# A change to a kernel

A Trainium2 kernel in raw Bass. Each change is traced through the code before it is run; then its result is given, and at the end why.

## The inputs

From the reference program:

~~~python
D_MODEL = 1024
BATCH = 1
SEQ = 256
DEPTH = 1
CHUNK = 64
EPS = 1e-6
GDN_HEADS = 8
GDN_DK = 128
GDN_DV = 128
GDN_QK = GDN_HEADS * GDN_DK
GDN_V = GDN_HEADS * GDN_DV
CONV_W = 4
RWKV_HEAD = 64
RWKV_WIDTH = D_MODEL
RWKV_HEADS = RWKV_WIDTH // RWKV_HEAD
DECAY_LORA = 64
AAA_LORA = 64
GATE_LORA = 128
RWKV_GN_EPS = 64e-5
GDN_QKV_COLS = 2 * GDN_QK + GDN_V
RWKV_COLS = 3 * RWKV_WIDTH + DECAY_LORA + AAA_LORA + GATE_LORA
IN_WIDTHS = (GDN_QKV_COLS, GDN_V, GDN_HEADS, GDN_HEADS, RWKV_COLS, D_MODEL, D_MODEL)
N_IN_COLS = GDN_QKV_COLS + GDN_V + 2 * GDN_HEADS + RWKV_COLS + 2 * D_MODEL
N_EXPERTS = 32
TOP_K = 4
D_FF = D_MODEL
SWIGLU_ALPHA = 1.702
SWIGLU_LIMIT = 7.0
MOE_BLOCK = 128
kernel_name = "hybrid_gdn_rwkv7_moe_block"
_drawn_inputs = setup_inputs
def setup_inputs(seed: int = 0) -> dict:
    key = jax.random.key(seed)
    ks = jax.random.split(key, 32)
    f32 = jnp.float32
    L, D = DEPTH, D_MODEL
    nrm = lambda k, shape, s: jax.random.normal(k, shape, f32) * s
    dt = jnp.exp(jax.random.uniform(ks[4], (L, GDN_HEADS), f32, math.log(1e-3), math.log(1e-1)))
    w0_base = jnp.linspace(-6.0, -1.0, RWKV_WIDTH, dtype=f32)
    return {
        "x": nrm(ks[0], (BATCH, SEQ, D), 1.0),
        "norm_mix": 1.0 + nrm(ks[1], (L, D), 0.1),
        "w_in": nrm(ks[2], (L, D, N_IN_COLS), D ** -0.5),
        "gdn_conv": nrm(ks[3], (L, CONV_W, GDN_QKV_COLS), CONV_W ** -0.5),
        "gdn_A_log": jnp.log(jax.random.uniform(ks[5], (L, GDN_HEADS), f32, 1.0, 16.0)),
        "gdn_dt_bias": dt + jnp.log(-jnp.expm1(-dt)),
        "gdn_norm": 1.0 + nrm(ks[6], (L, GDN_DV), 0.1),
        "rwkv_mu": jax.random.uniform(ks[7], (L, RWKV_COLS), f32),
        "rwkv_w0": w0_base + nrm(ks[8], (L, RWKV_WIDTH), 0.1),
        "rwkv_w2": nrm(ks[9], (L, DECAY_LORA, RWKV_WIDTH), 0.1),
        "rwkv_a0": nrm(ks[10], (L, RWKV_WIDTH), 0.1),
        "rwkv_a2": nrm(ks[11], (L, AAA_LORA, RWKV_WIDTH), AAA_LORA ** -0.5),
        "rwkv_g2": nrm(ks[12], (L, GATE_LORA, RWKV_WIDTH), GATE_LORA ** -0.5),
        "rwkv_k_k": 0.85 + nrm(ks[13], (L, RWKV_WIDTH), 0.05),
        "rwkv_k_a": 1.0 + nrm(ks[14], (L, RWKV_WIDTH), 0.05),
        "rwkv_r_k": nrm(ks[15], (L, RWKV_HEADS, RWKV_HEAD), 0.1),
        "rwkv_ln_w": 1.0 + nrm(ks[16], (L, RWKV_WIDTH), 0.1),
        "rwkv_ln_b": nrm(ks[17], (L, RWKV_WIDTH), 0.02),
        "proj_a": nrm(ks[18], (L, GDN_V, D), GDN_V ** -0.5),
        "proj_b": nrm(ks[19], (L, RWKV_WIDTH, D), RWKV_WIDTH ** -0.5),
        "w_out": nrm(ks[20], (L, D, D), D ** -0.5),
        "norm_ffn": 1.0 + nrm(ks[21], (L, D), 0.1),
        "router_w": nrm(ks[22], (L, D, N_EXPERTS), D ** -0.5),
        "router_b": nrm(ks[23], (L, N_EXPERTS), 0.01),
        "w_gate_up": nrm(ks[24], (L, N_EXPERTS, D, 2 * D_FF), D ** -0.5),
        "b_gate_up": nrm(ks[25], (L, N_EXPERTS, 2 * D_FF), 0.02),
        "w_down": nrm(ks[26], (L, N_EXPERTS, D_FF, D), D_FF ** -0.5),
        "b_down": nrm(ks[27], (L, N_EXPERTS, D), 0.02),
        "norm_final": 1.0 + nrm(ks[28], (D,), 0.1),
    }
def setup_inputs(seed=0):
    import zlib
    import numpy as np
    out = dict(_drawn_inputs(seed))
    spreads = {}
    factors = {'b_gate_up': 5.396, 'b_down': 6.261}
    for name, (base, spread) in spreads.items():
        noise = np.random.default_rng([zlib.crc32(name.encode()), seed]).standard_normal(out[name].shape)
        drawn = base * np.exp(spread * noise) if base else spread * noise
        out[name] = __import__('jax').numpy.asarray(drawn.astype(out[name].dtype))
    for name, factor in factors.items():
        out[name] = (out[name] * factor).astype(out[name].dtype)
    return out
~~~

## The kernel

This version passes the check below. Parts that the changes do not touch are left out, as marked.

~~~python
from contextlib import ExitStack
from math import exp
import numpy as np
import concourse.bass as bass
from concourse import mybir
F32 = mybir.dt.float32
I32 = mybir.dt.int32
U32 = mybir.dt.uint32
U8 = mybir.dt.uint8
ALU = mybir.AluOpType
ACT = mybir.ActivationFunctionType
AX = mybir.AxisListType
P = 128
T = 256
NT = T // P
D = 1024
KT = D // P
HEADS = 8
# ... lines 19 to 23 left out
DECAY = exp(-0.5)
# ... lines 25 to 32 stand in the diff
(P_MU, P_A0, P_KK, P_KA, P_RK, P_LNW, P_LNB, P_NF, P_GN) = (PB + r for r in (0, 26, 34, 42, 50, 58, 66, 74, 82))
ROWS_B = 83
def shape_constants(slots=SLOTS):
# ... lines 36 to 42 left out
    c[:, K_INC:K_INC + P] = incl
    c[:, K_STR:K_STR + P] = strict
# ... lines 45 to 50 stand in the diff
    c[:, K_COL + 8:K_COL + 16] = [b * slots if b * slots < T else 1e9 for b in range(8)]
# ... lines 52 to 57 left out
def hybrid_block(nc, A, slots=SLOTS):
    ctx = ExitStack()
    with ctx:
# ... lines 61 to 63 left out
        def S(name):
            if name not in sems:
                sems[name] = ctx.enter_context(nc.semaphore(name))
            return sems[name]
        cst = sb("cst", [P, K_N])
        msk = sb("msk", [P, (LEVELS - 1) * 2 * P], U8)
        lvl = sb("lvl", [P, 2 * P], U8)
        par = sb("par", [P, 2 * P])
        omm = sb("omm", [P, 26])
        omka = sb("omka", [P, 8])
        small = sb("small", [P, 256])
        lora = sb("lora", [P, 2, T])
        x = sb("x", [P, NT, D])
        ring = sb("ring", [P, 6 * 2048])
        scr = sb("scr", [P, 6 * 2048])
        arena = sb("arena", [P, 11 * 2048])
        passes = sb("passes", [1, 1], I32)
        ps = ctx.enter_context(nc.psum_tensor("ps", [P, 8, 512], F32))
        rows = scr[0:8, 10240:10240 + 6 * T].rearrange("p (w t) -> p w t", w=6)
        R = [arena[:, 2048 * r:2048 * (r + 1)] for r in range(11)]
        W3 = [r.rearrange("p (m t) -> p m t", m=8) for r in R]
        W4 = [r.rearrange("p (c m t) -> p c m t", c=2, m=8) for r in R]
        def C(k, n=P, rows_=P):
            return cst[0:rows_, k:k + n]
        ident, ones, blk = C(K_ID), C(K_ONE), C(K_BLK)
# ... lines 89 to 94 stand in the diff
        hT = W3[0]
        KQ = arena[:, 2048:6144].rearrange("p (h c w t) -> p h c w t", h=8, c=2, w=2)
        AR = arena[:, 2048:6144].rearrange("p (m c w t) -> p m c w t", m=8, c=2, w=2)
# ... lines 98 to 104 stand in the diff
        En = scr[:, 2064:4112].rearrange("p (m c t) -> p m c t", m=8, c=2)
        AA, T1, SQ = (scr[:, 4112 + 2048 * n:6160 + 2048 * n] for n in range(3))
        LS = ring[:, 4096:8192]
        ss, rstd = small[:, 0:2], small[:, 2:4]
        cc, ncc = small[:, 8:24], small[:, 24:40]
        dsc = small[:, 40:48]
        alog, dtb, negA = small[0:8, 56:57], small[0:8, 57:58], small[0:8, 58:59]
        tb = small[:, 64:128].rearrange("p (w c h) -> p w c h", w=4, c=2)
# ... lines 113 to 150 left out
        def _(sp):
# ... lines 152 to 158 left out
            for name, n in (("rwkv_mu", 26), ("rwkv_a0", 8), ("rwkv_k_k", 8), ("rwkv_k_a", 8), ("rwkv_r_k", 8),
                            ("rwkv_ln_w", 8), ("rwkv_ln_b", 8), ("norm_ffn", 8), ("gdn_norm", 1)):
                src = A[name].rearrange("l h n -> l (h n)") if name == "rwkv_r_k" else A[name]
# ... lines 162 to 223 left out
        def _(pe):
            mm, tr = nc.tensor.matmul, nc.tensor.transpose
# ... lines 226 to 260 left out
            pe.wait_ge(S("act_first"), 38)
# ... lines 262 to 270 stand in the diff
            ins.then_inc(S("tb_ready"), 1)
            pe.wait_ge(S("conv_done"), 12)
            for w in range(4):
# ... lines 274 to 281 stand in the diff
                    pe.wait_ge(S("head_done"), h - 1)
                mm(ps[:, b, :], cst[0:8, K_SEL + P * h:K_SEL + P * (h + 1)], rows[0:8, 0:2, :].rearrange("h w t -> h (w t)"), start=True, stop=True)
                for c in range(NT):
# ... lines 285 to 349 left out
            for h in range(HEADS):
                b = (0, 1, 4, 5)[h // 2]
                o0, o1 = (ps[:, b, T * (h % 2) + P * c:T * (h % 2) + P * (c + 1)] for c in range(2))
                mm(o0, hs(U, h), MM[:, 2 * h, 1, :], start=True, stop=True)
                mm(o1, hs(S1, h), hs(QD, h), start=True, stop=False)
# ... lines 355 to 363 stand in the diff
            for u in range(4):
                c, n = u // 2, u % 2
# ... lines 366 to 413 stand in the diff
                YS, KB = R[9][:, 0:512], R[9][:, 1024:2048]
                SS = R[9][:, 512:768]
                U0, U1 = scr[:, 8192:8704], scr[:, 8704:9216]
# ... lines 417 to 448 left out
                for h in range(8):
# ... lines 450 to 455 left out
                    mm(o1, U1[:, 64 * h:64 * h + 64], MM[:, 2 * h + 1, 1, :], start=False, stop=False)
                    ins = mm(o1, SS[q, 64 * m:64 * m + 64], AR[q, 4 * hf + m, 1, 1, :], start=False, stop=True)
                ins.then_inc(S("rot_ready"), 1)
# ... lines 459 to 474 stand in the diff
                    pe.wait_ge(S("yb_ready"), 1)
                if u % 2 == 0:
                    pe.wait_ge(S(f"panel_in{(20 + q) % 3}"), (16 * 7, 16 * 9, 16 * 11, 16 * 8)[q])
                src = W3[5] if u < 4 else W3[10]
# ... lines 479 to 580 left out
        def _(act):
# ... lines 582 to 586 left out
            act.wait_ge(S("act_step"), 1)
            act.wait_ge(S("cst_in"), 16)
            af(rstd, ss, ACT.Sqrt, scale=1.0 / D, bias=col(0)).then_inc(S("ss_ready"), 1)
            act.wait_ge(S("mm_ready"), MM0 + 1)
            af(rows[0:8, 5, :], ps[0:8, 0, T:2 * T], ACT.Copy).then_inc(S("act_first"), 1)
            act.wait_ge(S("mm_ready"), MM0 + 2)
# ... lines 593 to 598 stand in the diff
                    b = (2 + u) % HB
                    act.wait_ge(S("mm_ready"), 18 * i + (MM0 + 3 + u))
                    if u < 6:
                        if u:
                            act.wait_ge(S("conv_done"), 6 * i + u)
                        for f in range(2):
                            ins = af(R[3][:, T * f:T * (f + 1)], ps[:, b, T * f:T * (f + 1)], ACT.Copy,
                                     scale=par[:, bass.ds(4 * i + (8 + 24 * 3 + 8 * j + 2 * half + f), 1)])
# ... lines 607 to 609 left out
                    elif u < 8:
                        if u == 6:
                            act.wait_ge(S("conv_done"), 6 * i + 6)
                        af(R[3][:, 1024 + 512 * half:1536 + 512 * half], ps[:, b, :], ACT.Sigmoid).then_inc(S("act_first"), 1)
                    elif u < 14:
                        for f in range(2):
                            t = 8 * (j - 4) + 2 * half + f
                            ins = af(R[4 + j][:, bass.ds(1024 * i + T * (2 * half + f), T)], ps[:, b, T * f:T * (f + 1)], ACT.Copy,
                                     scale=omm[:, bass.ds(4 * i + t, 1)])
# ... lines 619 to 655 stand in the diff
                        act.wait_ge(S("w_ready"), 4 * l + (24 * v + g + 1))
                        af(WS[:, 512 * g:512 * (g + 1)], ps[:, g, :], ACT.Copy).then_inc(S("w_copied"), 1)
                for g in range(4):
                    act.wait_ge(S("w_ready"), 24 * v + 4 * (LEVELS - 2) + g + 1)
                    af(WS[64:P, 512 * g:512 * (g + 1)].rearrange("p (u t) -> p u t", u=4)[:, :, 0:64],
                       ps[64:P, g, 0:T].rearrange("p (u t) -> p u t", u=4), ACT.Copy).then_inc(S("w_copied"), 1)
# ... lines 662 to 665 left out
            af(two(U[:, 0:1024]), ps[:, 0:2, :], ACT.Copy).then_inc(S("gu0_copied"), 1)
            act.wait_ge(S("gs1_ready"), 1)
            af(two(R[4][:, 1024:2048]), ps[:, 4:6, :], ACT.Copy).then_inc(S("gs1_copied"), 1)
            act.wait_ge(S("gu1_ready"), 1)
            af(two(U[:, 1024:2048]), ps[:, 2:4, :], ACT.Copy).then_inc(S("gu1_copied"), 1)
# ... lines 671 to 681 stand in the diff
            for m in range(8):
# ... lines 683 to 703 stand in the diff
                    if c == 0:
                        af(R[9][:, 0:512], ps[:, 0, :], ACT.Copy).then_inc(S("ry_copied"), 1)
# ... lines 706 to 710 left out
                    act.wait_ge(S("ru_ready"), 2 * hf + c + 1)
                    af(scr[:, 8192 + 512 * c:8704 + 512 * c], ps[:, (1, 6)[c], :], ACT.Copy, scale=-1.0).then_inc(S("ru_copied"), 1)
                act.wait_ge(S("rot_ready"), hf + 1)
                af(two(R[10][:, 1024 * hf:1024 * (hf + 1)]), ps[:, 2:4, :], ACT.Copy).then_inc(S("rot_read"), 1)
# ... lines 715 to 723 stand in the diff
            ins.then_inc(S("act_step"), 1)
            act.wait_ge(S("act_step"), 3)
            af(small[:, 130:132], small[:, 128:130], ACT.Sqrt, scale=1.0 / D, bias=col(0)).then_inc(S("ms2_ready"), 1)
# ... lines 727 to 745 left out
        def _(dve):
            V = nc.vector
            steps = [0]
            def then(ins):
                steps[0] += 1
                ins.then_inc(S("dve_step"), 1)
                dve.wait_ge(S("dve_step"), steps[0])
# ... lines 753 to 768 left out
            V.tensor_copy(msk[:, :], scr[:, 0:(LEVELS - 1) * 2 * P]).then_inc(S("msk_read"), 1)
            dve.wait_ge(S("act_first"), 1)
            V.tensor_copy(rows[0:8, 4, :], ps[0:8, 0, 0:T]).then_inc(S("dve_free"), 1)
            dve.wait_ge(S("act_first"), 2)
            for f in range(2):
# ... lines 774 to 779 stand in the diff
                    b = (2 + u) % HB
                    dve.wait_ge(S("act_first"), 18 * i + (u + 3))
# ... lines 782 to 799 left out
                    elif u < 8:
                        V.tensor_tensor(R[5][:, bass.ds(1024 * i + 512 * half, 512)], ps[:, b, :], R[3][:, 1024 + 512 * half:1536 + 512 * half],
                                        ALU.mult).then_inc(S("dve_free"), 1)
                    else:
                        for f in range(2):
                            out = R[4 + j][:, bass.ds(1024 * i + T * (2 * half + f) + 1, T - 1)]
                            ins = V.scalar_tensor_tensor(out=out, in0=ps[:, b, T * f:T * (f + 1) - 1],
# ... lines 807 to 845 stand in the diff
                then(V.tensor_tensor(ct(DI), ct(DM), both(incl), ALU.mult))
                prod = ps[:, b + 1, :].rearrange("p (c w t) -> p c w t", c=2, w=2)
# ... lines 848 to 857 stand in the diff
                    dve.wait_ge(S("t_ready"), 28 * v + g + 1)
                    V.copy_predicated(TI[:, 4 * g:4 * g + 4, :], mask(msk, 0), four(4 + 2 * (g % 2)))
                    V.copy_predicated(TT[:, 4 * g:4 * g + 4, :], mask(msk, 1), MM[:, 4 * g:4 * g + 4, 0, :]).then_inc(S("t_done"), 1)
                with dve.Fori(0, LEVELS - 2) as l:
# ... lines 862 to 864 left out
                    for g in range(4):
                        dve.wait_ge(S("t_ready"), 4 * l + (28 * v + g + 5))
                        dve.sem_inc(S("t_seen"), 1)
                        for w, t in enumerate((TI, TT)):
                            ins = V.copy_predicated(t[:, 4 * g:4 * g + 4, :], mask(lvl, w), four(4 + 2 * (g % 2) + w))
                        ins.then_inc(S("t_done"), 1)
# ... lines 871 to 877 stand in the diff
            two = lambda a: ps[:, a:a + 2, :].rearrange("p b (h t) -> p (b h) t", h=4)
# ... lines 879 to 888 left out
            for q in range(4):
# ... lines 890 to 899 stand in the diff
                dve.wait_ge(S("rg_ready"), q + 1)
                ins = V.tensor_scalar(cc[:, 4 * q:4 * q + 4], ps[:, (0, 1, 4, 5)[q], P // 2 - 1::P], DECAY, None, ALU.mult)
# ... lines 902 to 906 left out
            V.tensor_scalar(ncc, cc, -1.0, None, ALU.mult)
# ... lines 908 to 934 stand in the diff
                dve.wait_ge(S("rs_ready"), hf + 1)
                V.tensor_tensor(R[9][:, 512:768].rearrange("p (m v) -> p m v", m=4), ps[:, 4, 0:256].rearrange("p (m v) -> p m v", m=4),
                                dsc[:, 4 * hf:4 * hf + 4].unsqueeze(2).broadcast_to([P, 4, 64]), ALU.mult).then_inc(S("rs_copied"), 1)
            dve.wait_ge(S("rot_read"), 2)
            for q in range(4):
                o = R[10][:, 512 * q:512 * (q + 1)]
# ... lines 941 to 952 stand in the diff
# ... lines 953 to 1072 left out
        def _(pool):
            G = nc.gpsimd
            pool.wait_ge(S("got_ready"), 4)
# ... lines 1076 to 1094 stand in the diff
def kernel(**inputs):
# ... lines 1096 to 1111 left out
~~~

## The check

Each version is built for the chip and then run in the instruction-level simulator with its race detector on. The run must end, and the outputs must be finite and agree with the reference within bounds. A version can fail by a data race, a semaphore race, a deadlock, NaN or inf, wrong values, a read of memory that it has not written, or a refusal by the build. The simulator fills memory that was never written with NaN and refuses most reads of bytes that still belong to an earlier tile.

## Change 1, to the kernel above

~~~diff
--- before.py
+++ after.py
@@ -25,8 +25,8 @@
 GLU_ALPHA, GLU_LIMIT = 1.702, 7.0
 C_Q, C_K, C_V, C_Z, C_B, C_A = 0, 1024, 2048, 3072, 4096, 4104
 C_R, C_RK, C_RV, C_LORA, C_GA, C_GB = 4112, 5136, 6160, 7184, 7440, 8464
-K_ID, K_ONE, K_BLK, K_INC, K_STR, K_M4, K_SEL, K_IOTA, K_COL = 0, 128, 256, 384, 512, 640, 1152, 2176, 2304
-K_N = 2320
+K_ID, K_ONE, K_BLK, K_INC, K_STR, K_M4, K_SEL, K_IOTA, K_COL, K_UNI, K_DUO = 0, 128, 256, 384, 512, 640, 1152, 2176, 2304, 2320, 2336
+K_N = 2368
 LEVELS = 7
 ROWS_A = 8 + 4 * 24
 PB = 128
@@ -45,6 +45,10 @@
     c[:, K_M4:K_M4 + 4 * P] = np.concatenate([-strict, incl, strict, incl], 1)
     for h in range(HEADS):
         c[h, K_SEL + h * P:K_SEL + (h + 1) * P] = 1
+        for w in range(2):
+            c[64 + 2 * h + w, K_SEL + h * P + 64 * w:K_SEL + h * P + 64 * w + 64] = 1
+    c[:, K_UNI + 7] = 1
+    c[:64, K_DUO + 14] = c[64:, K_DUO + 15] = 1
     j = np.arange(P) % 64
     c[:, K_IOTA:K_IOTA + P] = np.where(j < slots, j, -1000)
     c[:, K_COL:K_COL + 8] = [EPS, P * EPS, GN_EPS, 1.0, 0, 0, 0, 0]
@@ -89,6 +93,12 @@
         incl, strict = C(K_INC), C(K_STR)
         def col(j):
             return cst[:, K_COL + j:K_COL + j + 1]
+        def uni(h):
+            return cst[:, K_UNI + 7 - h:K_UNI + 15 - h]
+        def duo(m):
+            return cst[:, K_DUO + 14 - 2 * m:K_DUO + 30 - 2 * m]
+        def spread(m, duos=False):
+            return cst[64:80, K_SEL + P * m:K_SEL + P * (m + 1)] if duos else cst[0:8, K_SEL + P * m:K_SEL + P * (m + 1)]
         def cols8(j, n=T, k=8):
             return par[:, j:j + k].unsqueeze(2).broadcast_to([P, k, n])
         panel = [ring[:, s * 4096:(s + 1) * 4096].rearrange("p (k c) -> p k c", k=KT) for s in range(3)]
@@ -98,7 +108,10 @@
         BK = arena[:, 6144:10240].rearrange("p (m c w t) -> p m c w t", m=8, c=2, w=2)
         MM = scr[:, 0:8192].rearrange("p (u w t) -> p u w t", u=16, w=4)
         TI = scr[:, 8192:10240].rearrange("p (u t) -> p u t", u=16)
-        TI2 = scr[:, 8192:9216]
+        TI2 = scr[:, 8192:10240]
+        GN2 = scr[0:8, 0:512]
+        ON = R[1][0:8, 0:T]
+        RN, RV = R[1][64:80, 0:T], R[0][64:80, 0:T]
         QDt = R[4][:, 0:1024]
         TT = scr[:, 10240:12288].rearrange("p (u t) -> p u t", u=16)
         Ep = scr[:, 0:2064].rearrange("p (m c t) -> p m c t", m=8, c=2)
@@ -262,9 +275,12 @@
             pe.wait_ge(S("dve_free"), 30)
             for u in range(8):
                 pe.wait_ge(S("gsq_ready"), u + 1)
-                mm(ps[:, u, :], ones, scr[:, 512 * u:512 * (u + 1)], start=True, stop=True).then_inc(S("gnm_ready"), 1)
+                for f in range(2):
+                    h, w = 2 * (u // 2) + f, u % 2
+                    ins = mm(ps[0:8, 7, T * w:T * (w + 1)], uni(h), scr[:, 512 * u + T * f:512 * u + T * (f + 1)],
+                             start=h == 0, stop=h == HEADS - 1, skip_group_check=True)
+            ins.then_inc(S("norm_sums"), 1)
             pe.wait_ge(S("gate_row"), 5)
-            pe.wait_ge(S("gnm_read"), 8)
             for w in range(4):
                 for c in range(NT):
                     ins = tr(ps[:, 6, 8 * (2 * w + c):8 * (2 * w + c) + 8], rows[0:8, w, P * c:P * (c + 1)], cst[0:8, 0:8])
@@ -274,8 +290,13 @@
                 for q in range(4):
                     ins = tr(ps[:, w, P * q:P * (q + 1)], W3[4][:, 4 * (w % 2) + q, P * (w // 2):P * (w // 2 + 1)], ident)
                 ins.then_inc(S("vT_ready"), 1)
+            pe.wait_ge(S("norm_inverse"), 1)
+            for h in range(HEADS):
+                if h >= 2:
+                    pe.wait_ge(S("norm_used"), h - 1)
+                mm(ps[:, 4 + h % 2, :], spread(h), GN2, start=True, stop=True).then_inc(S("norm_spread"), 1)
             pe.wait_ge(S("vT_read"), 4)
-            pe.wait_ge(S("kq_ready"), 8)
+            pe.wait_ge(S("norm_used"), 8)
             for h in range(HEADS):
                 b = 2 * (h % 2)
                 if h >= 2:
@@ -355,9 +376,10 @@
                 ins = mm(o1, U[:, 1024 + P * h:1024 + P * (h + 1)], MM[:, 2 * h + 1, 1, :], start=False, stop=True)
                 if h % 2:
                     ins.then_inc(S("got_ready"), 1)
-            for q in range(4):
-                pe.wait_ge(S("osq_ready"), q + 1)
-                mm(ps[:, (2, 3, 6, 7)[q], :], ones, R[1][:, 512 * q:512 * (q + 1)], start=True, stop=True).then_inc(S("onm_ready"), 1)
+            for h in range(HEADS):
+                pe.wait_ge(S("osq_ready"), h // 2 + 1)
+                ins = mm(ps[0:8, 2, 0:T], uni(h), R[1][:, T * h:T * (h + 1)], start=h == 0, stop=h == HEADS - 1)
+            ins.then_inc(S("norm_sums"), 1)
             pe.wait_ge(S("panel_in1"), 16 * 10)
             pe.wait_ge(S("lora_act"), 1)
             pe.wait_ge(S("got_read"), 4)
@@ -366,48 +388,62 @@
                 b = (0, 1, 4, 5)[u]
                 mm(ps[:, b, :], lora[0:64, 0, P * c:P * (c + 1)], LS[0:64, 512 * n:512 * (n + 1)], start=True, stop=False)
                 mm(ps[:, b, :], cst[0:1, K_ONE:K_ONE + P], LS[0:1, 2048 + 512 * n:2560 + 512 * n], start=False, stop=True).then_inc(S("rz_ready"), 1)
-            pe.wait_ge(S("onm_read"), 4)
+            pe.wait_ge(S("norm_inverse"), 2)
+            for h in range(HEADS):
+                ins = mm(ps[:, (2, 3, 6, 7)[h // 2], T * (h % 2):T * (h % 2 + 1)], spread(h), ON, start=True, stop=True)
+                if h % 2:
+                    ins.then_inc(S("norm_spread"), 1)
             for m in range(8):
                 b = (2, 3, 6, 7)[m // 2]
+                pe.wait_ge(S("norm_used"), m // 2 + 9)
                 ins = mm(ps[:, b, T * (m % 2):T * (m % 2 + 1)], LS[64:128, P * m:P * (m + 1)], lora[64:128, 0, :], start=True, stop=True)
                 if m % 2:
                     ins.then_inc(S("raa_ready"), 1)
             SG = R[0].rearrange("p (c d) -> p c d", c=2)
+            pe.wait_ge(S("rz_read"), 4)
             for m in range(8):
                 b = (0, 1, 4, 5)[m // 2]
-                if m % 2 == 0:
-                    pe.wait_ge(S("rz_read"), 4)
                 for c in range(NT):
                     ins = mm(ps[:, b, P * (2 * (m % 2) + c):P * (2 * (m % 2) + c + 1)], SG[:, c, P * m:P * (m + 1)], incl, start=True, stop=True)
                 if m % 2:
                     ins.then_inc(S("rg_ready"), 1)
             pe.wait_ge(S("raa_read"), 8)
             pe.wait_ge(S("rsq_ready"), 1)
-            for q in range(4):
-                mm(ps[:, (2, 3, 6, 7)[q], :], blk, SQ[:, 512 * q:512 * (q + 1)], start=True, stop=True).then_inc(S("rnm_ready"), 1)
-            pe.wait_ge(S("rexp_done"), 1)
-            for w in range(4):
-                for q in range(4):
-                    ins = tr(ps[:, (0, 1, 4, 5)[w], P * q:P * (q + 1)], W3[10][:, 4 * (w % 2) + q, P * (w // 2):P * (w // 2 + 1)], ident)
-                ins.then_inc(S("rv_ready"), 1)
-            pe.wait_ge(S("rnm_read"), 4)
+            for m in range(8):
+                ins = mm(ps[64:80, 2, 0:T], duo(m), SQ[:, T * m:T * (m + 1)], start=m == 0, stop=m == 7)
+            ins.then_inc(S("norm_sums"), 1)
+            pe.wait_ge(S("norm_inverse"), 3)
+            for m in range(8):
+                ins = mm(ps[:, (3, 6, 7, 2)[m // 2], T * (m % 2):T * (m % 2 + 1)], spread(m, True), RN, start=True, stop=True)
+                if m % 2:
+                    ins.then_inc(S("norm_spread"), 1)
+            pe.wait_ge(S("norm_used"), 16)
             pe.wait_ge(S("rrk_ready"), 1)
             for q in range(4):
-                mm(ps[:, (2, 3, 6, 7)[q], :], blk, R[8][:, 512 * q:512 * (q + 1)], start=True, stop=True).then_inc(S("rbn_ready"), 1)
+                mm(ps[:, (2, 3, 6, 7)[q], :], blk, SQ[:, 512 * q:512 * (q + 1)], start=True, stop=True).then_inc(S("rbn_ready"), 1)
             V = R[0].rearrange("p (c d) -> p c d", c=2)
             for hf in range(2):
-                pe.wait_ge(S("prep_done"), 1)
-                pe.wait_ge(S("rv_read"), 4)
+                pe.wait_ge(S("prep_done"), hf + 1)
                 if hf:
                     pe.wait_ge(S("rot_read"), 1)
                 for u in range(16):
                     m, p, c = 4 * hf + u // 4, (u // 2) % 2, u % 2
                     q = slice(64 * p, 64 * p + 64)
+                    b = (0, 1, 4, 5)[u % 4]
+                    if hf == 0 and u == 2:
+                        pe.wait_ge(S("rexp_done"), 2)
                     if u >= 4:
                         pe.wait_ge(S("rm_read"), 16 * hf + u - 3)
                     rhs = AR[q, m, c, :, :].rearrange("p w t -> p (w t)")
-                    mm(ps[:, u % 4, 0:T], BK[q, m, c, 0, :], rhs, start=True, stop=True)
-                    mm(ps[:, u % 4, T:2 * T], BK[q, m, c, 1, :], rhs, start=True, stop=True).then_inc(S("rm_ready"), 1)
+                    mm(ps[:, b, 0:T], BK[q, m, c, 0, :], rhs, start=True, stop=True)
+                    mm(ps[:, b, T:2 * T], BK[q, m, c, 1, :], rhs, start=True, stop=True).then_inc(S("rm_ready"), 1)
+                if hf == 0:
+                    pe.wait_ge(S("rbn_read"), 4)
+                    for w in range(4):
+                        for q in range(4):
+                            ins = tr(ps[:, (6, 7, 2, 3)[w], P * q:P * (q + 1)], W3[10][:, 4 * (w % 2) + q, P * (w // 2):P * (w // 2 + 1)], ident)
+                        ins.then_inc(S("rv_ready"), 1)
+                    pe.wait_ge(S("rv_read"), 4)
                 pe.wait_ge(S("rm_read"), 16 * (hf + 1))
                 inverse(1 + hf)
                 vh = lambda c, h: V[:, c, 512 * hf + 64 * h:512 * hf + 64 * h + 64]
@@ -459,16 +495,22 @@
             pe.wait_ge(S("rot_read"), 2)
             for q in range(4):
                 mm(ps[:, 4 + q, :], blk, R[10][:, 512 * q:512 * (q + 1)], start=True, stop=True).then_inc(S("rmu_ready"), 1)
-            for q in range(4):
-                pe.wait_ge(S("rvs_ready"), q + 1)
-                mm(ps[:, q, :], blk, R[0][:, 512 * q:512 * (q + 1)], start=True, stop=True).then_inc(S("rvr_ready"), 1)
+            for m in range(8):
+                pe.wait_ge(S("rvs_ready"), m // 2 + 1)
+                ins = mm(ps[64:80, 0, 0:T], duo(m), R[0][:, T * m:T * (m + 1)], start=m == 0, stop=m == 7)
+            ins.then_inc(S("norm_sums"), 1)
             pe.wait_ge(S("rmu_read"), 4)
             for m in range(8):
                 ins = mm(ps[:, 4 + m // 2, T * (m % 2):T * (m % 2 + 1)], LS[:, 1024 + P * m:1024 + P * (m + 1)], lora[:, 1, :], start=True, stop=True)
                 if m % 2:
                     ins.then_inc(S("gg_ready"), 1)
+            pe.wait_ge(S("norm_inverse"), 4)
+            for m in range(8):
+                ins = mm(ps[:, m // 2, T * (m % 2):T * (m % 2 + 1)], spread(m, True), RV, start=True, stop=True)
+                if m % 2:
+                    ins.then_inc(S("norm_spread"), 1)
             pe.wait_ge(S("ya_ready"), 1)
-            pe.wait_ge(S("rvr_read"), 4)
+            pe.wait_ge(S("norm_used"), 20)
             for u in range(8):
                 q = u // 2
                 if u == 4:
@@ -593,6 +635,17 @@
             act.wait_ge(S("par_ready"), 1)
             af(lora[:, 0, :], ps[:, 1, 0:T], ACT.Copy, scale=omm[:, 24:25])
             af(lora[:, 1, :], ps[:, 1, T:2 * T], ACT.Copy, scale=omm[:, 25:26]).then_inc(S("act_first"), 1)
+            act.wait_ge(S("dve_free"), 1)
+            af(rows[:, 1, :], rows[:, 4, :], ACT.Sigmoid).then_inc(S("gate_row"), 1)
+            act.wait_ge(S("row_in"), 32)
+            act.wait_ge(S("gate_row"), 2)
+            af(negA, alog, ACT.Exp)
+            af(rows[:, 3, :], rows[:, 3, :], ACT.Exp).then_inc(S("act_step"), 1)
+            act.wait_ge(S("act_step"), 2)
+            af(rows[:, 3, :], rows[:, 3, :], ACT.Ln, bias=cst[0:8, K_COL + 3:K_COL + 4]).then_inc(S("gate_row"), 1)
+            act.wait_ge(S("gate_row"), 4)
+            af(rows[:, 2, :], rows[:, 0, :], ACT.Exp)
+            af(rows[:, 3, :], rows[:, 3, :], ACT.Exp).then_inc(S("gate_row"), 1)
             with act.Fori(0, 2) as i:
                 for u in range(18):
                     j, half = u // 2, u % 2
@@ -619,37 +672,31 @@
                         ins.then_inc(S("act_first"), 1)
                     else:
                         af(R[6 + (j - 7)][:, bass.ds(1024 * i + 512 * half, 512)], ps[:, b, :], ACT.Sigmoid).then_inc(S("act_first"), 1)
+            act.wait_ge(S("dve_free"), 2)
+            af(lora[0:64, 0, :], lora[0:64, 0, :], ACT.Tanh)
+            af(lora[:, 1, :], lora[:, 1, :], ACT.Sigmoid).then_inc(S("lora_act"), 1)
             act.wait_ge(S("msk_read"), 1)
             act.wait_ge(S("conv_done"), 12)
             for u in range(8):
                 af(scr[:, 512 * u:512 * (u + 1)].rearrange("p (h c t) -> p h c t", h=2, c=2), KQ[:, 2 * (u // 2):2 * (u // 2) + 2, :, u % 2, :],
                    ACT.Square).then_inc(S("gsq_ready"), 1)
-            act.wait_ge(S("dve_free"), 30)
-            act.wait_ge(S("act_first"), 38)
-            af(rows[:, 1, :], rows[:, 4, :], ACT.Sigmoid).then_inc(S("gate_row"), 1)
-            act.wait_ge(S("row_in"), 32)
-            act.wait_ge(S("gate_row"), 2)
-            af(negA, alog, ACT.Exp)
-            af(rows[:, 3, :], rows[:, 3, :], ACT.Exp).then_inc(S("act_step"), 1)
-            act.wait_ge(S("act_step"), 2)
-            af(rows[:, 3, :], rows[:, 3, :], ACT.Ln, bias=cst[0:8, K_COL + 3:K_COL + 4]).then_inc(S("gate_row"), 1)
-            act.wait_ge(S("gate_row"), 4)
-            af(rows[:, 2, :], rows[:, 0, :], ACT.Exp)
-            af(rows[:, 3, :], rows[:, 3, :], ACT.Exp).then_inc(S("gate_row"), 1)
-            for u in range(8):
-                act.wait_ge(S("gnm_ready"), u + 1)
-                af(scr[:, 4096 + 512 * u:4608 + 512 * u], ps[:, u, :], ACT.Sqrt, scale=float(P) if u % 2 else 1.0, bias=col(u % 2)).then_inc(S("gnm_read"), 1)
+            act.wait_ge(S("norm_sums"), 1)
+            af(GN2[:, 0:T], ps[0:8, 7, 0:T], ACT.Sqrt, bias=cst[0:8, K_COL:K_COL + 1])
+            af(GN2[:, T:2 * T], ps[0:8, 7, T:2 * T], ACT.Sqrt, scale=float(P), bias=cst[0:8, K_COL + 1:K_COL + 2]).then_inc(S("norm_roots"), 1)
             for w in range(4):
                 act.wait_ge(S("vT_ready"), w + 1)
                 af(R[3][:, 1024 * (w // 2) + 512 * (w % 2):1024 * (w // 2) + 512 * (w % 2) + 512], ps[:, w, :], ACT.Copy).then_inc(S("vT_read"), 1)
-            DM, EG = TI2[:, 0:256], TI2[:, 768:896]
-            for h in range(HEADS):
+            for h in range(HEADS):
+                o = 1024 * (h % 2)
+                DM, EG = TI2[:, o:o + 256], TI2[:, o + 768:o + 896]
                 act.wait_ge(S("gd_ready"), h + 1)
                 af(DM, DM, ACT.Exp)
                 af(EG, ps[:, 2 * (h % 2), P:2 * P], ACT.Exp).then_inc(S("ge_ready"), 1)
             def inverse(v):
                 WS = R[9] if v else R[0]
-                act.wait_ge(*[(S("head_done"), 8), (S("prep_done"), 1), (S("rot_ready"), 1)][v])
+                act.wait_ge(*[(S("head_done"), 8), (S("prep_done"), 2), (S("rot_ready"), 1)][v])
+                if v == 1:
+                    act.wait_ge(S("rbn_ready"), 4)
                 af(TI, ident.unsqueeze(1).broadcast_to([P, 16, P]), ACT.Copy).then_inc(S("ti_ready"), 1)
                 with act.Fori(0, LEVELS - 2) as l:
                     for g in range(4):
@@ -671,11 +718,8 @@
             for q in range(4):
                 act.wait_ge(S("got_ready"), q + 1)
                 af(R[1][:, 512 * q:512 * (q + 1)], ps[:, (0, 1, 4, 5)[q], :], ACT.Square).then_inc(S("osq_ready"), 1)
-            for q in range(4):
-                act.wait_ge(S("onm_ready"), q + 1)
-                af(R[1][:, 512 * q:512 * (q + 1)], ps[:, (2, 3, 6, 7)[q], :], ACT.Sqrt, scale=1.0 / P, bias=col(0)).then_inc(S("onm_read"), 1)
-            af(lora[0:64, 0, :], lora[0:64, 0, :], ACT.Tanh)
-            af(lora[:, 1, :], lora[:, 1, :], ACT.Sigmoid).then_inc(S("lora_act"), 1)
+            act.wait_ge(S("norm_sums"), 2)
+            af(ON, ps[0:8, 2, 0:T], ACT.Sqrt, scale=1.0 / P, bias=cst[0:8, K_COL:K_COL + 1]).then_inc(S("norm_roots"), 1)
             for u in range(4):
                 act.wait_ge(S("rz_ready"), u + 1)
                 af(R[0][:, 512 * u:512 * (u + 1)], ps[:, (0, 1, 4, 5)[u], :], ACT.Sigmoid).then_inc(S("rz_read"), 1)
@@ -683,21 +727,23 @@
                 act.wait_ge(S("raa_ready"), m // 2 + 1)
                 af(AA[:, T * m:T * (m + 1)], ps[:, (2, 3, 6, 7)[m // 2], T * (m % 2):T * (m % 2 + 1)], ACT.Sigmoid,
                    bias=par[:, P_A0 + m:P_A0 + m + 1]).then_inc(S("raa_read"), 1)
+            act.wait_ge(S("norm_sums"), 3)
+            af(RN, ps[64:80, 2, 0:T], ACT.Sqrt, bias=cst[64:80, K_COL:K_COL + 1]).then_inc(S("norm_roots"), 1)
             act.wait_ge(S("rcc_ready"), 1)
+            af(Ep[:, :, :, 0], cc.rearrange("p (m c) -> p m c", m=8), ACT.Exp)
+            af(dsc, dsc, ACT.Exp)
             for m in range(8):
                 for c in range(NT):
                     src = ps[:, (0, 1, 4, 5)[m // 2], P * (2 * (m % 2) + c):P * (2 * (m % 2) + c + 1)]
                     af(Ep[:, m, c, 1:P + 1], src, ACT.Exp, scale=-DECAY, bias=cc[:, 2 * m + c:2 * m + c + 1])
-                    af(En[:, m, c, :], src, ACT.Exp, scale=DECAY, bias=ncc[:, 2 * m + c:2 * m + c + 1])
-            af(Ep[:, :, :, 0], cc.rearrange("p (m c) -> p m c", m=8), ACT.Exp)
-            af(dsc, dsc, ACT.Exp).then_inc(S("rexp_done"), 1)
-            for q in range(4):
-                act.wait_ge(S("rnm_ready"), q + 1)
-                af(SQ[:, 512 * q:512 * (q + 1)], ps[:, (2, 3, 6, 7)[q], :], ACT.Sqrt, bias=col(0)).then_inc(S("rnm_read"), 1)
-            for w in range(4):
-                act.wait_ge(S("rv_ready"), w + 1)
-                af(R[0][:, 1024 * (w // 2) + 512 * (w % 2):1024 * (w // 2) + 512 * (w % 2) + 512], ps[:, (0, 1, 4, 5)[w], :], ACT.Copy).then_inc(S("rv_read"), 1)
+                    ins = af(En[:, m, c, :], src, ACT.Exp, scale=DECAY, bias=ncc[:, 2 * m + c:2 * m + c + 1])
+                if m % 4 == 3:
+                    ins.then_inc(S("rexp_done"), 1)
             for hf in range(2):
+                if hf == 0:
+                    for w in range(4):
+                        act.wait_ge(S("rv_ready"), w + 1)
+                        af(R[0][:, 1024 * (w // 2) + 512 * (w % 2):1024 * (w // 2) + 512 * (w % 2) + 512], ps[:, (6, 7, 2, 3)[w], :], ACT.Copy).then_inc(S("rv_read"), 1)
                 inverse(1 + hf)
                 for c in range(NT):
                     act.wait_ge(S("ry_ready"), 2 * hf + c + 1)
@@ -715,9 +761,8 @@
             for q in range(4):
                 act.wait_ge(S("rmu_read"), q + 1)
                 af(R[0][:, 512 * q:512 * (q + 1)], R[10][:, 512 * q:512 * (q + 1)], ACT.Square).then_inc(S("rvs_ready"), 1)
-            for q in range(4):
-                act.wait_ge(S("rvr_ready"), q + 1)
-                af(R[0][:, 512 * q:512 * (q + 1)], ps[:, q, :], ACT.Sqrt, scale=1.0 / 64, bias=col(2)).then_inc(S("rvr_read"), 1)
+            act.wait_ge(S("norm_sums"), 4)
+            af(RV, ps[64:80, 0, 0:T], ACT.Sqrt, scale=1.0 / 64, bias=cst[64:80, K_COL + 2:K_COL + 3]).then_inc(S("norm_roots"), 1)
             act.wait_ge(S("x1_ready"), 4)
             for c in range(NT):
                 ins = af(R[1][:, D * c:D * (c + 1)], x[:, c, :], ACT.Square, accum_out=small[:, 128 + c:129 + c])
@@ -774,6 +819,21 @@
                 ins = V.scalar_tensor_tensor(out=lora[:, f, 1:T], in0=ps[:, 1, T * f:T * f + T - 1], scalar=par[:, P_MU + 24 + f:P_MU + 25 + f],
                                              in1=lora[:, f, 1:T], op0=ALU.mult, op1=ALU.add)
             ins.then_inc(S("dve_free"), 1)
+            dve.wait_ge(S("gate_row"), 1)
+            dve.wait_ge(S("row_in"), 32)
+            then(V.tensor_scalar(rows[:, 2, :], rows[:, 5, :], dtb, None, ALU.add))
+            V.scalar_tensor_tensor(out=rows[:, 3, :], in0=rows[:, 2, :], scalar=-1.0, in1=rows[:, 2, :], op0=ALU.mult, op1=ALU.min).then_inc(S("gate_row"), 1)
+            dve.wait_ge(S("gate_row"), 3)
+            then(V.scalar_tensor_tensor(out=rows[:, 3, :], in0=rows[:, 2, :], scalar=0.0, in1=rows[:, 3, :], op0=ALU.max, op1=ALU.add))
+            then(V.tensor_scalar(rows[:, 2, :], rows[:, 3, :], negA, -1.0, ALU.mult, ALU.mult))
+            for c in range(NT):
+                s = slice(P * c, P * (c + 1))
+                ins = V.tensor_tensor_scan(rows[:, 0, s], cst[0:8, K_ONE:K_ONE + P], rows[:, 2, s], 0.0, ALU.mult, ALU.add)
+            then(ins)
+            for c in range(NT):
+                s = slice(P * c, P * (c + 1))
+                ins = V.tensor_scalar(rows[:, 3, s], rows[:, 0, s], -1.0, rows[:, 0, P * (c + 1) - 1:P * (c + 1)], ALU.mult, ALU.add)
+            ins.then_inc(S("gate_row"), 1)
             with dve.Fori(0, 2) as i:
                 for u in range(14):
                     j, half = u // 2, u % 2
@@ -807,39 +867,29 @@
                                                          scalar=par[:, bass.ds(4 * i + (P_MU + 8 * (j - 4) + 2 * half + f), 1)],
                                                          in1=out, op0=ALU.mult, op1=ALU.add)
                         ins.then_inc(S("dve_free"), 1)
-            dve.wait_ge(S("gate_row"), 1)
-            dve.wait_ge(S("row_in"), 32)
-            then(V.tensor_scalar(rows[:, 2, :], rows[:, 5, :], dtb, None, ALU.add))
-            V.scalar_tensor_tensor(out=rows[:, 3, :], in0=rows[:, 2, :], scalar=-1.0, in1=rows[:, 2, :], op0=ALU.mult, op1=ALU.min).then_inc(S("gate_row"), 1)
-            dve.wait_ge(S("gate_row"), 3)
-            then(V.scalar_tensor_tensor(out=rows[:, 3, :], in0=rows[:, 2, :], scalar=0.0, in1=rows[:, 3, :], op0=ALU.max, op1=ALU.add))
-            then(V.tensor_scalar(rows[:, 2, :], rows[:, 3, :], negA, -1.0, ALU.mult, ALU.mult))
-            for c in range(NT):
-                s = slice(P * c, P * (c + 1))
-                ins = V.tensor_tensor_scan(rows[:, 0, s], cst[0:8, K_ONE:K_ONE + P], rows[:, 2, s], 0.0, ALU.mult, ALU.add)
-            then(ins)
-            for c in range(NT):
-                s = slice(P * c, P * (c + 1))
-                ins = V.tensor_scalar(rows[:, 3, s], rows[:, 0, s], -1.0, rows[:, 0, P * (c + 1) - 1:P * (c + 1)], ALU.mult, ALU.add)
-            ins.then_inc(S("gate_row"), 1)
-            for u in range(8):
-                dve.wait_ge(S("gnm_read"), u + 1)
-                r = scr[:, 4096 + 512 * u:4608 + 512 * u]
-                then(V.reciprocal(r, r))
-                v = KQ[:, 2 * (u // 2):2 * (u // 2) + 2, :, u % 2, :]
-                V.tensor_tensor(v, v, r.rearrange("p (h c t) -> p h c t", h=2, c=2), ALU.mult).then_inc(S("kq_ready"), 1)
+            dve.wait_ge(S("norm_roots"), 1)
+            V.reciprocal(GN2, GN2).then_inc(S("norm_inverse"), 1)
+            for h in range(HEADS):
+                dve.wait_ge(S("norm_spread"), h + 1)
+                v = KQ[:, h, :, :, :].rearrange("p c w t -> p w c t")
+                V.tensor_tensor(v, v, ps[:, 4 + h % 2, :].rearrange("p (w c t) -> p w c t", w=2, c=2), ALU.mult).then_inc(S("norm_used"), 1)
             dve.wait_ge(S("tb_ready"), 1)
             then(V.tensor_copy(small[:, 64:128], ps[:, 6, 0:64]))
-            DM, DI, DS, EG = TI2[:, 0:256], TI2[:, 256:512], TI2[:, 512:768], TI2[:, 768:896]
             ct = lambda r: r.rearrange("p (c t) -> p c t", c=2)
             both = lambda m: m.unsqueeze(1).broadcast_to([P, 2, P])
+            work = lambda h: [TI2[:, 1024 * (h % 2) + a:1024 * (h % 2) + b] for a, b in ((0, 256), (256, 512), (512, 768), (768, 896))]
             dve.wait_ge(S("vT_ready"), 4)
-            for h in range(HEADS):
-                b = 2 * (h % 2)
+            def differences(h):
                 dve.wait_ge(S("head_ready"), h + 1)
                 for c in range(NT):
-                    ins = V.tensor_scalar(DM[:, P * c:P * (c + 1)], ps[:, b, P * c:P * (c + 1)], tb[:, 0, c, h:h + 1], 0.0, ALU.subtract, ALU.min)
+                    ins = V.tensor_scalar(work(h)[0][:, P * c:P * (c + 1)], ps[:, 2 * (h % 2), P * c:P * (c + 1)], tb[:, 0, c, h:h + 1], 0.0, ALU.subtract, ALU.min)
                 ins.then_inc(S("gd_ready"), 1)
+            differences(0)
+            for h in range(HEADS):
+                b = 2 * (h % 2)
+                DM, DI, DS, EG = work(h)
+                if h < HEADS - 1:
+                    differences(h + 1)
                 dve.wait_ge(S("ge_ready"), h + 1)
                 V.tensor_tensor(QDt[:, P * h:P * (h + 1)], KQ[:, h, 1, 1, :], EG, ALU.mult)
                 V.tensor_tensor(ct(DS), ct(DM), both(C(K_M4)), ALU.mult)
@@ -848,10 +898,10 @@
                 V.tensor_tensor(MM[:, 2 * h:2 * h + 2, 1, :], prod[:, :, 1, :], ct(DI), ALU.mult)
                 then(V.tensor_tensor(DS, ps[:, b, T:2 * T], DS, ALU.mult))
                 V.tensor_tensor(MM[:, 2 * h:2 * h + 2, 0, :], prod[:, :, 0, :], ct(DS), ALU.mult).then_inc(S("head_done"), 1)
-            def identities():
-                then(V.tensor_copy(TT, ident.unsqueeze(1).broadcast_to([P, 16, P])))
             def inverse(v):
                 dve.wait_ge(S("ti_ready"), v + 1)
+                if v:
+                    dve.wait_ge(S("tt_ready"), v)
                 four = lambda b: ps[:, b, :].rearrange("p (u t) -> p u t", u=4)
                 mask = lambda r, w: r[:, P * w:P * (w + 1)].unsqueeze(1).broadcast_to([P, 4, P])
                 for g in range(4):
@@ -871,7 +921,7 @@
                 for g in range(4):
                     dve.wait_ge(S("t_ready"), 28 * v + 4 * (LEVELS - 1) + g + 1)
                     V.tensor_copy(TT[0:64, 4 * g:4 * g + 4, 64:P], ps[0:64, 4 + 2 * (g % 2), 0:T].rearrange("p (u t) -> p u t", u=4)).then_inc(S("t_done"), 1)
-            identities()
+            then(V.tensor_copy(TT, ident.unsqueeze(1).broadcast_to([P, 16, P])))
             inverse(0)
             hd = lambda r, k=8: r.rearrange("p (h t) -> p h t", h=k)
             tbc = lambda w, c: tb[:, w, c, :].unsqueeze(2).broadcast_to([P, 8, P])
@@ -890,10 +940,18 @@
                 dve.wait_ge(S("osq_ready"), q + 1)
                 V.tensor_copy(R[2][:, 512 * q:512 * (q + 1)], ps[:, (0, 1, 4, 5)[q], :]).then_inc(S("got_read"), 1)
             dve.wait_ge(S("got_read"), 4)
-            dve.wait_ge(S("onm_read"), 4)
-            then(V.reciprocal(R[1], R[1]))
-            then(V.scalar_tensor_tensor(out=R[2], in0=R[2], scalar=par[:, P_GN:P_GN + 1], in1=R[1], op0=ALU.mult, op1=ALU.mult))
-            V.tensor_tensor(R[5], R[2], R[5], ALU.mult).then_inc(S("ya_ready"), 1)
+            dve.wait_ge(S("norm_roots"), 2)
+            V.reciprocal(ON, ON).then_inc(S("norm_inverse"), 1)
+            then(V.scalar_tensor_tensor(out=R[5], in0=R[2], scalar=par[:, P_GN:P_GN + 1], in1=R[5], op0=ALU.mult, op1=ALU.mult))
+            for q in range(4):
+                o = R[5][:, 512 * q:512 * (q + 1)]
+                dve.wait_ge(S("norm_spread"), q + 9)
+                V.tensor_tensor(o, ps[:, (2, 3, 6, 7)[q], :], o, ALU.mult).then_inc(S("norm_used"), 1)
+            for m in range(8):
+                dve.wait_ge(S("raa_read"), m + 1)
+                ins = V.tensor_scalar(BK[:, m, :, 1, :], AA[:, T * m:T * (m + 1)].rearrange("p (c t) -> p c t", c=2),
+                                      par[:, P_KA + m:P_KA + m + 1], omka[:, m:m + 1], ALU.mult, ALU.add)
+            then(ins)
             ccv = cc.rearrange("p (m c) -> p m c", m=8)
             dsv = small[:, 48:56]
             for q in range(4):
@@ -908,27 +966,38 @@
             V.tensor_tensor(dsc, dsv, ccv[:, :, 1], ALU.subtract).then_inc(S("rcc_ready"), 1)
             m4 = lambda r: r.rearrange("p (m c t) -> p m c t", m=8, c=2)
             dve.wait_ge(S("rsq_ready"), 1)
-            dve.wait_ge(S("rnm_read"), 4)
-            then(V.reciprocal(SQ, SQ))
-            then(V.tensor_tensor(T1, T1, SQ, ALU.mult))
-            dve.wait_ge(S("rexp_done"), 1)
-            dve.wait_ge(S("ya_ready"), 1)
-            then(V.tensor_tensor(AR[:, :, :, 0, :], m4(T1), Ep[:, :, :, 0:P], ALU.mult))
-            V.tensor_tensor(T1, T1, AA, ALU.mult).then_inc(S("rbe_done"), 1)
-            dve.wait_ge(S("rbe_done"), 1)
-            V.tensor_tensor(BK[:, :, :, 0, :], m4(T1), En, ALU.mult)
-            V.tensor_tensor(AR[:, :, :, 1, :], m4(R[8]), Ep[:, :, :, 1:P + 1], ALU.mult).then_inc(S("rrho_done"), 1)
+            V.tensor_tensor(m4(R[9]), m4(R[9]), BK[:, :, :, 1, :], ALU.mult).then_inc(S("rk_ready"), 1)
+            dve.wait_ge(S("norm_roots"), 3)
+            V.reciprocal(RN, RN).then_inc(S("norm_inverse"), 1)
             for q in range(4):
-                dve.wait_ge(S("rbn_ready"), q + 1)
-                ins = V.tensor_tensor(R[8][:, 512 * q:512 * (q + 1)], ps[:, (2, 3, 6, 7)[q], :], R[10][:, 512 * q:512 * (q + 1)], ALU.mult)
-            ins.then_inc(S("prep_done"), 1)
+                o = T1[:, 512 * q:512 * (q + 1)]
+                dve.wait_ge(S("norm_spread"), q + 13)
+                V.tensor_tensor(o, ps[:, (3, 6, 7, 2)[q], :], o, ALU.mult).then_inc(S("norm_used"), 1)
+            dve.wait_ge(S("norm_used"), 16)
+            V.tensor_tensor(AA, T1, AA, ALU.mult).then_inc(S("rta_ready"), 1)
+            dve.wait_ge(S("rta_ready"), 1)
+            dve.wait_ge(S("rk_ready"), 1)
             for hf in range(2):
-                if hf:
-                    dve.wait_ge(S("rot_ready"), 1)
-                identities()
+                m = slice(4 * hf, 4 * hf + 4)
+                dve.wait_ge(S("rexp_done"), hf + 1)
+                V.tensor_tensor(AR[:, m, :, 0, :], m4(T1)[:, m], Ep[:, m, :, 0:P], ALU.mult)
+                V.tensor_tensor(AR[:, m, :, 1, :], m4(R[8])[:, m], Ep[:, m, :, 1:P + 1], ALU.mult)
+                if hf == 0:
+                    V.tensor_tensor(BK[:, m, :, 1, :], m4(R[9])[:, m], En[:, m], ALU.mult)
+                else:
+                    dve.wait_ge(S("rbk_ready"), 1)
+                V.tensor_tensor(BK[:, m, :, 0, :], m4(AA)[:, m], En[:, m], ALU.mult).then_inc(S("prep_done"), 1)
+            dve.wait_ge(S("prep_done"), 2)
+            for hf in range(2):
                 for u in range(16):
                     dve.wait_ge(S("rm_ready"), 16 * hf + u + 1)
-                    V.tensor_tensor(MM[:, u, :, :].rearrange("p w t -> p (w t)"), ps[:, u % 4, :], C(K_M4, 4 * P), ALU.mult).then_inc(S("rm_read"), 1)
+                    V.tensor_tensor(MM[:, u, :, :].rearrange("p w t -> p (w t)"), ps[:, (0, 1, 4, 5)[u % 4], :], C(K_M4, 4 * P), ALU.mult).then_inc(S("rm_read"), 1)
+                    if hf == 0 and u in (5, 7, 9, 11):
+                        q = (u - 5) // 2
+                        if q == 0:
+                            dve.wait_ge(S("rrk_ready"), 1)
+                        dve.wait_ge(S("rbn_ready"), q + 1)
+                        V.tensor_tensor(R[8][:, 512 * q:512 * (q + 1)], ps[:, (2, 3, 6, 7)[q], :], R[10][:, 512 * q:512 * (q + 1)], ALU.mult).then_inc(S("rbn_read"), 1)
                 inverse(1 + hf)
                 dve.wait_ge(S("rkb_ready"), hf + 1)
                 V.tensor_copy(R[9][:, 1024:2048].rearrange("p (b c) -> p b c", b=2), ps[:, 2:4, :]).then_inc(S("rkb_copied"), 1)
@@ -941,12 +1010,17 @@
                 dve.wait_ge(S("rmu_ready"), q + 1)
                 V.scalar_tensor_tensor(out=o, in0=ps[:, 4 + q, :], scalar=-1.0 / 64, in1=o, op0=ALU.mult, op1=ALU.add).then_inc(S("rmu_read"), 1)
             dve.wait_ge(S("rmu_read"), 4)
-            dve.wait_ge(S("rvr_read"), 4)
-            o8 = W3[10]
-            then(V.reciprocal(R[0], R[0]))
-            then(V.tensor_tensor(R[10], R[10], R[0], ALU.mult))
-            then(V.tensor_tensor(o8, o8, cols8(P_LNW), ALU.mult))
-            then(V.tensor_tensor(o8, o8, cols8(P_LNB), ALU.add))
+            dve.wait_ge(S("norm_roots"), 4)
+            V.reciprocal(RV, RV).then_inc(S("norm_inverse"), 1)
+            for m in range(8):
+                o = R[10][:, T * m:T * (m + 1)]
+                dve.wait_ge(S("norm_spread"), m // 2 + 17)
+                ins = V.scalar_tensor_tensor(out=o, in0=o, scalar=par[:, P_LNW + m:P_LNW + m + 1], in1=ps[:, m // 2, T * (m % 2):T * (m % 2 + 1)],
+                                             op0=ALU.mult, op1=ALU.mult)
+                if m % 2:
+                    ins.then_inc(S("norm_used"), 1)
+            dve.wait_ge(S("norm_used"), 20)
+            dve.wait_ge(S("r8_ready"), 1)
             then(V.tensor_tensor(R[10], R[10], R[8], ALU.add))
             for q in range(4):
                 dve.wait_ge(S("gg_ready"), q + 1)
@@ -1076,19 +1150,20 @@
             G.tensor_tensor(T1.rearrange("p (m t) -> p m t", m=8), W3[9], cols8(P_KK), ALU.mult).then_inc(S("pool_step"), 1)
             pool.wait_ge(S("pool_step"), 1)
             G.tensor_tensor(SQ, T1, T1, ALU.mult).then_inc(S("rsq_ready"), 1)
-            pool.wait_ge(S("rbe_done"), 1)
-            A8 = AA.rearrange("p (m t) -> p m t", m=8)
-            m4 = lambda r: r.rearrange("p (m c t) -> p m c t", m=8, c=2)
-            for n, ins in enumerate((lambda: G.tensor_tensor(A8, A8, cols8(P_KA), ALU.mult),
-                                     lambda: G.tensor_tensor(A8, A8, omka[:, :].unsqueeze(2).broadcast_to([P, 8, T]), ALU.add),
-                                     lambda: G.tensor_tensor(R[9], R[9], AA, ALU.mult))):
-                ins().then_inc(S("pool_step"), 1)
-                pool.wait_ge(S("pool_step"), n + 2)
-            G.tensor_tensor(BK[:, :, :, 1, :], m4(R[9]), En, ALU.mult)
-            pool.wait_ge(S("rrho_done"), 1)
-            G.tensor_tensor(R[8], R[8], R[9], ALU.mult).then_inc(S("pool_step"), 1)
-            pool.wait_ge(S("pool_step"), 5)
-            G.tensor_tensor(W3[8], W3[8], cols8(P_RK), ALU.mult).then_inc(S("rrk_ready"), 1)
+            pool.wait_ge(S("norm_sums"), 3)
+            pool.wait_ge(S("rk_ready"), 1)
+            G.tensor_tensor(SQ, R[8], R[9], ALU.mult).then_inc(S("pool_step"), 1)
+            pool.wait_ge(S("pool_step"), 2)
+            G.tensor_tensor(SQ.rearrange("p (m t) -> p m t", m=8), SQ.rearrange("p (m t) -> p m t", m=8), cols8(P_RK), ALU.mult).then_inc(S("rrk_ready"), 1)
+            pool.wait_ge(S("rexp_done"), 2)
+            G.tensor_tensor(BK[:, 4:8, :, 1, :], R[9].rearrange("p (m c t) -> p m c t", m=8, c=2)[:, 4:8], En[:, 4:8], ALU.mult).then_inc(S("rbk_ready"), 1)
+            eye = ident.unsqueeze(1).broadcast_to([P, 16, P])
+            pool.wait_ge(S("rbn_ready"), 4)
+            G.tensor_copy(TT, eye).then_inc(S("tt_ready"), 1)
+            pool.wait_ge(S("rbn_read"), 4)
+            G.tensor_tensor(W3[8], W3[8], cols8(P_LNB), ALU.add).then_inc(S("r8_ready"), 1)
+            pool.wait_ge(S("rot_ready"), 1)
+            G.tensor_copy(TT, eye).then_inc(S("tt_ready"), 1)
 _NAMES = ["x", "norm_mix", "w_in", "gdn_conv", "gdn_A_log", "gdn_dt_bias", "gdn_norm", "rwkv_mu", "rwkv_w0", "rwkv_w2", "rwkv_a0",
           "rwkv_a2", "rwkv_g2", "rwkv_k_k", "rwkv_k_a", "rwkv_r_k", "rwkv_ln_w", "rwkv_ln_b", "proj_a", "proj_b", "w_out", "norm_ffn",
           "router_w", "router_b", "w_gate_up", "b_gate_up", "w_down", "b_down", "norm_final"]
~~~

### Trace

1. The hunks in order.
- Constants: K_UNI, K_DUO, K_N = 2368; selector rows 64..79; helpers `uni`, `duo`, `spread`; TI2 widened; GN2, ON, RN, RV.
- PE, GDN norm: sums into bank 7, spreads into banks 4/5, `norm_sums`, `norm_inverse`, `norm_spread`, `norm_used`.
- PE, output norm: sums in bank 2, spreads in 2, 3, 6, 7. RWKV norm: sums in bank 2 partitions 64..79; the half loop moves to banks 0, 1, 4, 5; `rv_ready` moves.
- PE tail: group norm sums in bank 0, spreads in 0..3, `norm_used` 20.
- ACT: gate rows moved early, lora activations moved, roots on small rows, `rexp_done` split in two.
- DVE: gate rows early, `differences(h)`, norm products read from PSUM, `ya_ready` line replaced, prep split in halves, `rbn_read`.
- Pool: `rk_ready`, `rrk_ready`, `rbk_ready`, `tt_ready`, `r8_ready`.

2. Selector bounds. `uni(h)` is columns 2327-h to 2335-h: h=0 gives 2327..2334, h=7 gives 2320..2327. The one at 2327 lands at position h. `duo(m)` starts at 2350-2m: m=0 ends at 2365, m=7 starts at 2336; the ones at 2350 and 2351 land at 2m and 2m+1. All lie inside 2368. `spread(m, True)` takes partitions 64..79, and RN and RV sit on the same partitions. Output `ps[64:80, ...]` starts at partition 64, a legal column tile. Closed.

3. Gate rows. `rows[:, 4, :]` is copied by DVE with `dve_free` 1, and ACT waits for 1. `gate_row` then runs ACT 1, DVE 2, ACT 3, DVE 4, ACT 5, each with its wait. `act_step` goes from 1 to 2, and the later wait for 3 still matches. The rows occupy scr columns 10240..11775, while Squares write 0..4095. Closed.

4. Bank 7 sums. Is the interleaving of two groups sound? The code is `h, w = 2 * (u // 2) + f, u % 2` with `start=h == 0`.
- u=0: (h=0, w=0) starts, h=1 adds, in columns 0..255.
- u=1: (h=0, w=1) starts in columns 256..511 of the same bank and quadrant.
- u=2: (h=2, w=0) has no start.

The Trainium skill's PSUM page says a starting matmul clears the written-bits of the whole 2 KiB bank in the quadrants written, so u=1 clears the bits of columns 0..255. At u=2 the w=0 product then overwrites instead of adding. `uni(2)` yields zero in rows 0 and 1, so the key sums of heads 0 and 1 become 0. Later trips add normally, up to u=6 and 7. `skip_group_check=True` silences a check and does not restore the bits.

5. Consequence of step 4. Rows 0 and 1 of GN2 become sqrt(1e-6) = 1e-3, with reciprocal 1000. The keys of heads 0 and 1 are scaled by 1000 instead of normalised. Products of keys grow by 1e6 over the raw ones, and the level-by-level inverse multiplies such entries repeatedly, so overflow is likely. At the least the values are wrong. The fault stands.

6. GDN spreads. PE at h=2 waits `norm_used` 1, at h=7 waits 6; DVE frees one per head. Banks 4 and 5 alternate and the read of each precedes its rewrite. Heads later wait `norm_used` 8. Closed.

7. `differences(h + 1)` issued ahead. At h=1 DVE waits `head_ready` 3, and PE's third head waits on `head_done`, which DVE has issued for head 0 before that. At h=6 `differences(7)` needs head 5 done, also earlier. Slots alternate at offsets 0 and 1024 in TI2. No cycle.

8. Output norm counts. `norm_spread` is 8 after GDN, then 9..12; DVE waits `q + 9`. `norm_used` becomes 9..12 and PE waits `m // 2 + 9`. `norm_inverse` 2 follows `norm_roots` 2 and `norm_sums` 2. Bank 2 is read by ACT before the spread rewrites it, through `norm_inverse`. These counts agree.

9. The removed line `V.tensor_tensor(R[5], R[2], R[5], ALU.mult).then_inc(S("ya_ready"), 1)` carried a semaphore. Who raises it now? The new R[5] code is `then(V.scalar_tensor_tensor(out=R[5], ...))`, which raises `dve_step`, and four products with `.then_inc(S("norm_used"), 1)`. No added line names `ya_ready`. DVE's own wait on it is removed, but PE's is an unchanged context line:
`pe.wait_ge(S("ya_ready"), 1)`,
after the group norm spreads. Could an omitted line raise it? Omitted lines are unchanged and cannot be inspected. In the passing code the removed product was what made R[5] ready, and both waits asked for 1. A second increment elsewhere could have let different increments meet the same wait. The printed lines therefore leave the wait with no producer.

10. What follows that wait. PE's `pe.wait_ge(S("norm_used"), 20)` and the projection matmuls sit behind it in the same queue. DVE can still finish its group norm product, because the spreads are issued before the wait. ACT waits later on `x1_ready` 4, which depends on the projections. The run stalls on every schedule.

11. RWKV norm. `norm_spread` 13..16 and `norm_used` 13..16 agree. The `duo` groups are sequential, m = 0..7 in one group, so no second start clears the bits. Bank 2 is rewritten last, by the pair m=6 and 7, after ACT read it. Closed.

12. Half loop. `rexp_done` reaches 1 after m=3 and 2 after m=7. PE waits 2 before u=2, the first use of bank 4, while banks 0 and 1 are covered by `prep_done` 1, which needs `rexp_done` 1. `rbn_read` is raised after u = 5, 7, 9, 11, and PE waits for 4 only after issuing all 16 products. `rbk_ready` needs only `rexp_done` 2 and earlier Pool work. Pool's first TT fill follows `rbn_ready` 4, and the second follows `rot_ready` 1. No cycle.

13. Tail counts. `norm_sums` 4, `norm_roots` 4, `norm_inverse` 4, `norm_spread` 17..20, `norm_used` 17..20 match. `r8_ready` follows `rbn_read` 4. Closed.

14. Weighing. Two faults stand: the orphaned `ya_ready` wait, which blocks PE on every schedule, and the bits cleared in bank 7, which damage heads 0 and 1. The second comes earlier in time, but how it shows (finite or overflowed) depends on magnitudes, and it may not stop the run. An endless wait ends any run that gets there, before outputs can be compared. The forecast is a hang, with NaN or inf from step 5 as the main alternative.

Verdict before the run: it deadlocks (chance of passing: 3 in 100).

### Result

The version produced NaN or inf.

~~~text
NonfiniteError: ps has 1773 nonfinite elements, 2.70538330078125%
~~~

## Trying a fix

Step 4's cleared bits cause it, with step 5's growth: 1773 elements at 2.705% imply 65536, one 128 by 512 bank of `ps`. Only the first matmul in bank 7 may start. Step 9's missing `ya_ready` producer is mended too, after `norm_used` 12.

~~~diff
--- before.py
+++ after.py
@@ -279,5 +279,5 @@
                     h, w = 2 * (u // 2) + f, u % 2
                     ins = mm(ps[0:8, 7, T * w:T * (w + 1)], uni(h), scr[:, 512 * u + T * f:512 * u + T * (f + 1)],
-                             start=h == 0, stop=h == HEADS - 1, skip_group_check=True)
+                             start=h + w == 0, stop=h == HEADS - 1, skip_group_check=True)
             ins.then_inc(S("norm_sums"), 1)
             pe.wait_ge(S("gate_row"), 5)
@@ -948,4 +948,6 @@
                 dve.wait_ge(S("norm_spread"), q + 9)
                 V.tensor_tensor(o, ps[:, (2, 3, 6, 7)[q], :], o, ALU.mult).then_inc(S("norm_used"), 1)
+            dve.wait_ge(S("norm_used"), 12)
+            dve.sem_inc(S("ya_ready"), 1)
             for m in range(8):
                 dve.wait_ge(S("raa_read"), m + 1)
~~~

The sole start clears the bank's bits; the w=1 group overwrites at its first write and both groups then add. DVE has issued all four output products before it waits for 12, so `ya_ready` follows their completion. An unprinted `ya_ready` producer would make a second increment, though that is unlikely. The many moved buffers and waits leave some risk of a race that the early NaN hid. Chance of passing: 80 in 100.

The patched version passed the check.

The pass confirms that the two hunks together suffice; neither was tested alone, and the patched version was not run on a chip. The patch cures the bank 7 fault and keeps both groups there. The `ya_ready` part adds a DVE wait: PE's waits up to `norm_used` 12 before the raa products already order the R[5] products, so dropping PE's `ya_ready` wait was the other place. "Only the first matmul in bank 7 may start" holds while the two groups are interleaved there; a separate bank per group, or finishing one group before the other starts, would also do.

## Why change 1 failed

The rule is on the Trainium skill's PSUM page: a starting matmul clears the written-bits of the whole bank in the quadrants it writes, so of two open groups there only the first matmul issued may start. Before the change each norm product with `ones` started and stopped by itself in its own bank. By the same page a chip would lose the sums too, with no error raised. For `ya_ready`, a wait needs a producer; the removed R[5] product was the printed one.

The trace in hindsight. Steps 4 and 5 reached the cause. Step 14 went wrong: it ranked the hang first because "An endless wait ends any run that gets there", and assumed without checking that the run would get there. `pe.wait_ge(S("ya_ready"), 1)` stands after the whole RWKV part, while the damaged keys enter `inverse(0)` much earlier.

Step 5 left the size at "overflow is likely". It could be estimated, though not bounded, since parts of the convolution are left out: the keys are raw conv outputs times 1000, so if the squares of the raw outputs are of rough size 0.1 to 1, a sum of 128 of them gives about 1e7 to 1e8. Merging blocks of 4 into 8 allows chains of up to seven such factors, beyond 3e38 unless beta or decay shrinks them greatly.

The second fault, `ya_ready` without a printed producer, was in the failing version, but the first run reported nonfinite values and shows nothing about the wait. The patched version supplies the increment, so its pass does not show whether the wait alone would have hung. Step 10's claim that `x1_ready` depends on the projections rests on no printed line.

To carry over. When a change interleaves two accumulation groups in one bank and quadrant, follow the written-bits past the second start, then carry the wrong sum through reciprocal and inverse to see whether it overflows before a later stuck wait is reached.
